# A change to a kernel

A Trainium2 kernel in raw Bass. Each change is traced through the code before it is run; then its result is given, and at the end why.

## The inputs

From the reference program:

~~~python
D_MODEL = 1024
BATCH = 1
SEQ = 256
DEPTH = 2
CHUNK = 64
Q_BLOCK = 128
N_A_LAYERS = DEPTH // 2
N_B_LAYERS = DEPTH - N_A_LAYERS
DIFF_HEAD_DIM = 64
DIFF_V_DIM = 2 * DIFF_HEAD_DIM
DIFF_HEADS = D_MODEL // DIFF_V_DIM
DIFF_WIDTH = DIFF_HEADS * DIFF_V_DIM
MLA_NOPE_DIM = 128
MLA_ROPE_DIM = 64
MLA_V_DIM = 128
MLA_HEADS = D_MODEL // MLA_V_DIM
MLA_Q_RANK = 384
MLA_KV_RANK = 256
ROPE_BASE = 10000.0
N_EXPERTS = 32
N_GROUPS = 8
TOP_K = 2
EXPERT_FF = 256
NORM_EPS = 1e-5
DEEPNORM_ALPHA = (2 * DEPTH) ** 0.25
DEEPNORM_BETA = (8 * DEPTH) ** -0.25
kernel_name = 'hybrid_diffattn_mla_moe_deepnorm'
_drawn_inputs = setup_inputs
def setup_inputs(seed: int = 0) -> dict:
    key = jax.random.key(seed)
    ks = jax.random.split(key, 19)
    d = D_MODEL
    def nrm(k, shape, scale):
        return jax.random.normal(k, shape, dtype=jnp.float32) * scale
    return {
        'x': nrm(ks[0], (BATCH, SEQ, d), 1.0),
        'diff_w_qkv': nrm(ks[1], (N_A_LAYERS, d, 3 * DIFF_WIDTH), d ** -0.5),
        'diff_lambda': nrm(ks[2], (N_A_LAYERS, 4, DIFF_HEAD_DIM), 0.1),
        'diff_subln_g': 1.0 + nrm(ks[3], (N_A_LAYERS, DIFF_V_DIM), 0.01),
        'diff_w_o': nrm(ks[4], (N_A_LAYERS, DIFF_WIDTH, d), DEEPNORM_BETA * DIFF_WIDTH ** -0.5),
        'mla_w_kv_a': nrm(ks[5], (d, MLA_KV_RANK + MLA_ROPE_DIM), d ** -0.5),
        'mla_kv_norm_g': 1.0 + nrm(ks[6], (MLA_KV_RANK,), 0.01),
        'mla_w_kv_b': nrm(ks[7], (MLA_KV_RANK, MLA_HEADS * (MLA_NOPE_DIM + MLA_V_DIM)), MLA_KV_RANK ** -0.5),
        'mla_w_q_a': nrm(ks[8], (N_B_LAYERS, d, MLA_Q_RANK), d ** -0.5),
        'mla_q_norm_g': 1.0 + nrm(ks[9], (N_B_LAYERS, MLA_Q_RANK), 0.01),
        'mla_w_q_b': nrm(ks[10], (N_B_LAYERS, MLA_Q_RANK, MLA_HEADS * (MLA_NOPE_DIM + MLA_ROPE_DIM)), MLA_Q_RANK ** -0.5),
        'mla_w_o': nrm(ks[11], (N_B_LAYERS, MLA_HEADS * MLA_V_DIM, d), DEEPNORM_BETA * (MLA_HEADS * MLA_V_DIM) ** -0.5),
        'router_w': nrm(ks[12], (d, N_EXPERTS), d ** -0.5),
        'router_b': nrm(ks[13], (N_EXPERTS,), 0.01),
        'moe_w_gate': nrm(ks[14], (DEPTH, N_EXPERTS, d, EXPERT_FF), d ** -0.5),
        'moe_w_up': nrm(ks[15], (DEPTH, N_EXPERTS, d, EXPERT_FF), d ** -0.5),
        'moe_w_down': nrm(ks[16], (DEPTH, N_EXPERTS, EXPERT_FF, d), DEEPNORM_BETA * EXPERT_FF ** -0.5),
        'ln_g': 1.0 + nrm(ks[17], (DEPTH, 2, d), 0.01),
        'ln_b': nrm(ks[18], (DEPTH, 2, d), 0.01),
    }
def setup_inputs(seed=0):
    import zlib
    import numpy as np
    out = dict(_drawn_inputs(seed))
    spreads = {}
    factors = {'diff_subln_g': 8.0, 'mla_kv_norm_g': 8.0, 'mla_q_norm_g': 8.0}
    for name, (base, spread) in spreads.items():
        noise = np.random.default_rng([zlib.crc32(name.encode()), seed]).standard_normal(out[name].shape)
        drawn = base * np.exp(spread * noise) if base else spread * noise
        out[name] = jnp.asarray(drawn.astype(out[name].dtype))
    for name, factor in factors.items():
        out[name] = (out[name] * factor).astype(out[name].dtype)
    return out
~~~

## The kernel

This version passes the check below. Parts that the changes do not touch are left out, as marked.

~~~python
import math
from contextlib import ExitStack
import numpy as np
import concourse.bass as bass
from concourse import mybir
F32 = mybir.dt.float32
F32R = mybir.dt.float32r
BF16 = mybir.dt.bfloat16
I32 = mybir.dt.int32
ALU = mybir.AluOpType
ACT = mybir.ActivationFunctionType
AX = mybir.AxisListType
P = 128
SEQ = 256
TT = SEQ // P
D = 1024
KD = D // P
# ... lines 18 to 21 left out
DH = 64
NOPE, ROPE, KVR, QR = 128, 64, 256, 384
LAMBDA_INIT = 0.8 - 0.6 * math.exp(-0.3 * 0)
MLA_SCALE = (NOPE + ROPE) ** -0.5
EXPERTS, GROUPS, FF = 32, 8, 256
PER_GROUP = EXPERTS // GROUPS
WIN = 64
PAIRS = EXPERTS // 2
SETS = PAIRS // 2 + 1
SLOTS = 3
KEY = 1024
NSLOT = 2 * SEQ
BLOCKS = NSLOT // WIN
# ... lines 35 to 45 stand in the diff
SCORE_BANKS = (0, 1, 6, 7)
SORT_BANKS = (0, 1, 3, 6, 7, 4, 5, 2)
QKV_COLS = (0, 2, 4, 1, 3, 5)
MOVED = (1, 2, 3, 4, 5, 6)
WO_SPLIT, LAST_SPLIT = (21, 24, 25, 28, 29, 30, 31, 32), (22, 23, 26, 27)
OUT_BANKS = (6, 7, 0, 1)
X_PARTS = (3, 4, 7, 8)
A_LO = 3
RAW_BANKS = ((4, 5, 2, 3), (4, 5, 6, 7))
ROW_BANK = (3, 7)
PART_BANK = ((0, 6), (0, 2))
LOGIT_BANK = 1
REST_BANK = (4, 6)
START_WAIT, FIRST_WAIT, NORM_WAIT, TOP_WAIT, SORT_WAIT = 14, 3, (11, 0), 6, 0
GU = KD * FF
DN = (FF // P) * D
SLOT = 4 * GU + 2 * DN
CONST = {}
_at = 0
for _name, _n in (("ident", P), ("ones", P), ("mask", 3 * P // 2), ("cos", TT * 32), ("sin", TT * 32),
                  ("ecol", PAIRS), ("bcol", BLOCKS * PAIRS), ("rowc", 1), ("w8", GROUPS), ("key", EXPERTS), ("fold", EXPERTS)):
# ... lines 67 to 71 left out
def expert(i, j):
    return 2 * i + (1 - j if swapped(i) else j)
def shape_constants():
# ... lines 75 to 91 left out
    pairs = np.arange(PAIRS)
# ... lines 93 to 115 left out
def build(nc, consts, x, diff_w_qkv, diff_lambda, diff_subln_g, diff_w_o, mla_w_kv_a, mla_kv_norm_g, mla_w_kv_b,
          mla_w_q_a, mla_q_norm_g, mla_w_q_b, mla_w_o, router_w, router_b, moe_w_gate, moe_w_up, moe_w_down,
          ln_g, ln_b, out):
    with ExitStack() as ctx:
# ... lines 120 to 127 left out
        ring, ring_r = zip(*(sb_and_rounded(f"ring{s}", [P, SLOT]) for s in range(SLOTS)))
# ... lines 129 to 173 left out
        def heads_of(g):
            first = 4 * (g // 6) + 2 * (g % 2)
            return slice(first, first + 2)
# ... lines 177 to 194 left out
        lg = [a.rearrange("p (c n) -> p c n", c=2) for a in (
            scratch[:, 0:768], scratch[:, 768:1536], ring[0][:, 10240:11008], ring[0][:, 11008:11776])]
        aT = [scratch[:, 1536:1920], ring[0][:, 11776:12160]]
# ... lines 198 to 200 left out
        kva = ring[1][:, 0:2560].rearrange("p (k n) -> p k n", k=KD)
        qa, qa_lo = (r[1][:, 2560:5632].rearrange("p (k n) -> p k n", k=KD) for r in (ring, ring_r))
# ... lines 203 to 205 left out
        qb, qb_lo = (r[1][:, 5632:10240].rearrange("p (k n) -> p k n", k=QR // P) for r in (ring, ring_r))
        kvb, kvb_lo = (r[2][:, 0:4096].rearrange("p (k n) -> p k n", k=KVR // P) for r in (ring, ring_r))
# ... lines 208 to 229 left out
        pT = [scratch[:, 768:1152], ring[2][:, 0:384]]
        gb = [a.rearrange("p (s n) -> p s n", s=2) for a in (
            ring[1][:, 10240:SLOT], work[:, 0:2048])]
# ... lines 233 to 249 left out
        act_s = h_sb = scratch[:, 256:512]
        hT = [scratch[:, a:a + 256].rearrange("p (k c) -> p k c", k=FF // P) for a in (768, 512)]
        window_start = scratch[:, 1792:1792 + EXPERTS]
        g_tmp = scratch[:, 1024:1280]
        y_lo = [work_r[:, 7680:8192], scratch_r[:, 1280:1792]]
        gate_col, gate_col_0, at_col = (small[:, a:a + 1] for a in (16, 17, 18))
        def slot_gu(s, j):
            a = j * 2 * GU
            return ring[s][:, a:a + 2 * GU].rearrange("p (u k f) -> p u k f", u=2, k=KD)
        def slot_pair(s):
            return ring[s][:, 0:4 * GU].rearrange("p (j u k f) -> p j u k f", j=2, u=2, k=KD)
        def slot_dn(s, j):
# ... lines 262 to 277 stand in the diff
        x_hi_ready, w_hi_ready, w_lo_ready, w_pool_ready = (
            sem(n) for n in ("x_hi_ready", "w_hi_ready", "w_lo_ready", "w_pool_ready"))
        ld_qkv = [None] + [sem(f"ld_qkv{c}") for c in range(1, 6)]
        ld_qkv0 = [sem(f"ld_qkv0_{q}") for q in range(3)]
        ld_kva, ld_qa, ld_qb, ld_kvb = ld_qkv[1:5]
        ld_gb, x_first, x_second = sem("ld_ln"), sem("x_scaled_first"), sem("x_scaled_second")
        def gb_loaded(l, half=2):
            return ld_gb, 32 * (3 * l + half + 1)
        def scaled(x_sem, l, half=2):
            return x_sem, 3 * l + half + 1
        cast_ready, lam_ready, lam_exp = (sem(n) for n in ("cast_ready", "lam_ready", "lam_exp"))
        totals = {"ps": 4, "sb": KD}
# ... lines 290 to 301 left out
        o_lo_ready, slope_ready = sem("o_lo_ready"), sem("slope_ready")
        wo_ps = sem("wo_ps")
        z_ready = sem("z_ready")
        totals = {"var": TT, "sd": TT, "rstd": TT, "norm": TT + 1}
        sems = {n: sem("ln_" + n) for n in totals}
        ln = [Phase(sems, totals, n) for n in range(4)]
        mq = {n: sem("mla_" + n) for n in (
            "x_act", "x_dve", "a_ps", "sd", "c_ready", "kr_rot", "ct_ps", "c_hi", "ct_sb", "w_hi", "w_lo", "qr_ps", "qr_raw", "rope_dve",
            "qr_rot_pool", "b_ps", "b_act", "b_dve", "qt_ps", "qt_sb", "krt_ps")}
        def g_parts(i):
            return 4 * i + max(0, (i - 1) // 2)
        totals = {"lg_ps": 4, "router_act": 3, "logit": TT + 1, "m_ready": 1, "cnt_sb": 1,
# ... lines 314 to 335 stand in the diff
        ov = [{n: sem(f"ov_{n}{l}") for n in names} for l in range(2)]
        out_done = sem("out_done")
        dve_chain, act_chain, pool_chain = sem("dve_chain"), sem("act_chain"), sem("pool_chain")
        def for_pairs_4_up(eng, body):
            with eng.Fori(0, (PAIRS - 4) // (2 * SLOTS)) as it:
                for j in range(2 * SLOTS):
                    body(it * (2 * SLOTS) + (4 + j), 4 + j)
        def for_sets(eng, body):
            with eng.Fori(0, SETS - 3) as it:
                body(it * 2 + 2, it + 1)
        def overflow_steps(eng, body):
            with eng.Fori(0, BLOCKS) as r:
                with eng.Fori(0, PAIRS) as i:
                    body(i, r, r * PAIRS + i)
        def overflows(eng, l):
            eng.wait_ge(*mo[l]("offs_ready", 1))
            n = eng.value_load(offs[0:1, EXPERTS:EXPERTS + 1], min_val=0, max_val=NSLOT)
            return n > WIN
        def routing():
            c, at_ = {}, 0
            for name, n in (("score", 64), ("sel", 64), ("beaten", 192), ("place", 64), ("gs", 16),
# ... lines 357 to 377 left out
        def _(sp):
# ... lines 379 to 382 left out
            for ld, rows in zip(ld_qkv0, (slice(0, 2), slice(2, 4), slice(4, KD))):
                sp.dma_start(qkv_chunk(ring, 0)[:, rows, :], wq[:, rows, 0:512]).then_inc(ld, 16)
            for c in range(1, 6):
                cols = slice(QKV_COLS[c] * 512, (QKV_COLS[c] + 1) * 512)
                sp.dma_start(qkv_chunk(ring, c), wq[:, :, cols]).then_inc(ld_qkv[c], 16)
                if c == 2:
                    sp.dma_start(cst[:, P:], consts[:, P:CONSTS]).then_inc(ld_cst, 16)
            def load_wo(w, at_):
                sp.dma_start(ring[2][:, at_:at_ + HEADS * D].rearrange("p (h n) -> p h n", h=HEADS),
                             w[0].rearrange("(h p) n -> p h n", p=P)).then_inc(ld_wo, 16)
            sp.wait_ge(qkv_ps, 4)
            load_wo(diff_w_o, wo_a)
# ... lines 395 to 401 stand in the diff
                for j in experts:
                    sp.dma_start(down_of(i, j), moe_w_down[l, expert(i, j)].rearrange("(p k) n -> p k n", p=P))\
                      .then_inc(rings[l][s]["dn"], 16)
            def load_pair(l, i, s):
                load_gate_up(l, i, s)
                load_down(l, i, s)
            def load_ln(l):
                for i, w in enumerate((ln_g, ln_b)):
                    sp.dma_start(gb[l][:, i, :], w[l, 1].partition_broadcast(P)).then_inc(ld_gb, 16)
            def moe(l):
                def reload(i, s):
                    sp.wait_ge(*mo[l]("gu_ps", i - 2))
                    load_gate_up(l, i, s)
                    sp.wait_ge(*mo[l]("y_ps", i - 2))
                    load_down(l, i, s)
                def both_experts(w, i):
                    return w[l, 2 * i:2 * i + 2]
                sp.wait_ge(*mo[l]("offs_ready", 1))
                for r, row in enumerate(gb_rows):
# ... lines 421 to 468 stand in the diff
                load_gate_up(l, i, s, (0,))
                for part, ks in enumerate(slice(a, b) for a, b in zip((0,) + LAST_UP_PARTS, LAST_UP_PARTS)):
                    sp.dma_start(slot_pair(s)[:, :, 1, ks, :],
                                 both_experts(moe_w_up, i).rearrange("e (p k) f -> p e k f", k=KD)[:, :, ks, :])\
                      .then_inc((*last_up, rings[l][s]["up"])[part], 16)
                sp.wait_ge(*mo[l]("y_ps", i - 2))
                for c, cols in enumerate(LAST_DOWN_COLS):
                    for j in range(2):
                        sp.dma_start(slot_dn(s, j)[:, :, cols], moe_w_down[l, expert(i, j)]
                                     .rearrange("(p k) n -> p k n", p=P)[:, :, cols])\
                          .then_inc((*last_down, rings[l][s]["dn"])[c], 16)
            def overflow(l, more):
                with sp.If(more):
                    sp.wait_ge(*mo[l]("y_ps", PAIRS + 1))
                    def step(i, r, n):
                        sp.wait_ge(ov[l]["free"], n + 1)
                        for j in range(2):
                            for u, w in enumerate((moe_w_gate, moe_w_up)):
                                sp.dma_start(slot_gu(0, j)[:, u, :, :],
                                             w[l, i * 2 + j].rearrange("(p k) f -> p k f", k=KD))\
                                  .then_inc(ov[l]["w"], 16)
                            sp.dma_start(slot_dn(0, j), moe_w_down[l, i * 2 + j].rearrange("(p k) n -> p k n", p=P))\
                              .then_inc(ov[l]["w"], 16)
                    overflow_steps(sp, step)
                    sp.wait_ge(ov[l]["y_ps"], PAIRS * BLOCKS)
            sp.wait_ge(qkv_ps, 12)
            load_gate_up(0, 0, 0)
            load_gate_up(0, 1, 1, experts=(1,))
            load_down(0, 1, 1)
            sp.wait_ge(*at[0]("o_ps", HEADS))
            load_down(0, 0, 0)
            sp.wait_ge(wo_ps, 4)
            load_gate_up(0, 1, 1, experts=(0,))
# ... lines 502 to 504 left out
            sp.wait_ge(*mo[0]("gu_ps", 14))
            sp.dma_start(qa, mla_w_q_a[0].rearrange("(p k) n -> p k n", k=KD)).then_inc(ld_qa, 16)
            sp.dma_start(kva, mla_w_kv_a.rearrange("(p k) n -> p k n", k=KD)).then_inc(ld_kva, 16)
            sp.wait_ge(*mo[0]("y_ps", 14))
            load_ln(0)
            sp.dma_start(qb, mla_w_q_b[0].rearrange("(k p) n -> p k n", p=P)).then_inc(ld_qb, 16)
            sp.wait_ge(*mo[0]("y_ps", 15))
# ... lines 512 to 518 left out
            load_gate_up(1, 1, 1)
            sp.wait_ge(wo_ps, 8)
            load_down(1, 1, 1)
# ... lines 522 to 524 left out
            sp.wait_ge(*mo[1]("xg_ready", 2 * PAIRS - 2))
# ... lines 526 to 533 left out
        def _(pe):
# ... lines 535 to 539 left out
            def row_product(l):
                pe.wait_ge(z_ready, TT * l + 1)
                mm(psum[:, ROW_BANK[l], 0:2 * EXPERTS], ones, routing()["rows"], True, True).then_inc(mo[l]["lg_ps"], 1)
# ... lines 543 to 552 left out
            def products(dst, lhsT, rhs, first, last):
                (a_hi, a_lo), (b_hi, b_lo) = lhsT, rhs
                mm(dst, a_hi, b_hi, first, False)
                mm(dst, a_hi, b_lo, False, False)
                return mm(dst, a_lo, b_hi, False, last)
            def diff_attention():
# ... lines 559 to 564 left out
                for q in range(4):
                    def first_products(w, src, first, last):
                        for m in range(4):
                            for k in (2 * q, 2 * q + 1):
                                done = mm(psum[:, m, 0:SEQ], w[:, k, m * P:(m + 1) * P], src[:, k, :],
                                          first and k == 0, last and k == KD - 1)
# ... lines 571 to 590 left out
                def project_values(c, t, half):
                    if half == 0:
# ... lines 593 to 595 left out
                    for k in range(4 * half, 4 * half + 4):
                        last = products(psum[:, 6 + t, :], (xT_r[:, k, tok], x_lo[:, k, tok]),
                                        (w_hi[:, c % 2, k, :], qkv_chunk(ring_r, c)[:, k, :]), k == 0, k == KD - 1)
                    if half:
# ... lines 600 to 715 left out
            def mla_attention():
# ... lines 717 to 761 left out
                def group(g):
# ... lines 763 to 782 left out
                    else:
                        t, half = (g - 8) // 2, (g - 8) % 2
                        tok = slice(t * P, (t + 1) * P)
                        for k in range(KVR // P):
                            last = products(psum[:, B_BANKS[g], :], (ckvT[:, k, tok], ckv_lo[:, k, tok]),
                                            [w[:, k, 4 * half:4 * half + 4, NOPE:] for w in kv_w],
# ... lines 789 to 811 left out
                def scores(first):
                    heads = (first, first + 1)
                    if first >= 4:
                        pe.wait_ge(*s("e_ready", 2 * (first - 2)))
# ... lines 816 to 819 left out
                    for h, bank in zip(heads, banks):
                        mm(bank[:, 0:P], qnT[:, h, 0:P], knT[:, h, 0:P], False, False)
                        mm(bank[:, P:3 * P], qnT[:, h, P:SEQ], knT[:, h, :], False, False)
                    for h, bank, r in zip(heads, banks, rows):
                        mm(bank[:, 0:P], qr[r, h, 0:P], krT2[r, 0:P], False, False)
                    for h, bank, r in zip(heads, banks, rows):
# ... lines 826 to 879 left out
            def moe(l):
                m = mo[l]
                for t in range(TT):
                    pe.wait_ge(z_ready, TT * l + t + 1)
                    for half in range(2):
                        for k in range(4):
                            last = pe.transpose(psum[:, RAW_BANKS[l][2 * t + half], k * P:(k + 1) * P],
                                                xs[:, t, 4 * half + k::KD], ident)
                        last.then_inc(xt[2 * l + 1]["ps"], 1)
                def parts(t):
# ... lines 890 to 908 left out
                parts(0)
                pe.wait_ge(*x_copied(2 * l + 1))
                parts(1)
# ... lines 912 to 940 left out
                def sort(t, k):
                    for half, part in enumerate((tok_hi[t][:, k::KD], tok_lo[t][:, k * P:(k + 1) * P])):
                        last = mm(psum[:, SORT_BANKS[k], :], part, onehot_r[:, t, :],
                                  t == 0 and half == 0, t == TT - 1 and half == 1)
# ... lines 945 to 950 left out
                        if SORT_BANKS[k] == REST_BANK[1]:
                            pe.wait_ge(*m("lo_ready", TT))
                        sort(t, k)
                pe.wait_ge(*m("offs_ready", 1))
                for t in range(TT):
                    sort(t, KD - 1)
                def rows(t):
                    pe.wait_ge(*m("diag_ready", 4 * (t + 1)))
                    mm(psum[:, t, :], ones, diag[:, t, :, :].rearrange("p q n -> p (q n)"), True, True)\
                      .then_inc(m["row_ps"], 1)
                def gate_or_up(u, i, ks=range(KD)):
                    for k in ks:
# ... lines 963 to 969 stand in the diff
                    for k in range(KD):
                        for j in range(2):
                            last = mm(psum[j * WIN:(j + 1) * WIN, 6, :], xg[:, k, j * WIN:(j + 1) * WIN],
                                      slot_gu(s, j)[:, :, k, :], k == 0, k == KD - 1)
                    return last
                def transpose_h():
                    for k in range(FF // P):
                        last = pe.transpose(psum[:, 7, k * P:(k + 1) * P], h_sb[:, k::FF // P], ident)
                    return last
                def down_cols(i, b, cols, bank, opens, closes):
                    for k in range(FF // P):
                        for j in range(2):
                            last = mm(psum[j * WIN:(j + 1) * WIN, bank, 0:cols.stop - cols.start],
                                      hT[b][:, k, j * WIN:(j + 1) * WIN], down_of(i, j)[:, k, cols], opens and k == 0,
                                      closes and k == FF // P - 1)
# ... lines 985 to 987 left out
                def down(i, c):
# ... lines 989 to 991 left out
                    down_half(i, i % 2, c, i % 2 == 1 or i == 0, i % 2 == 0 or i == PAIRS - 1)\
                        .then_inc(m[("y0_ps", "y_ps")[c]], 1)
# ... lines 994 to 996 left out
                def scale_rows(half):
                    pe.wait_ge(*gb_loaded(l, 1))
                    for r, bank in zip((half, 2 + half), GB_BANKS[half]):
                        last = mm(psum[:, bank, :], ones[32 * r:32 * r + 1, :], gb_rows[r], True, True)
                    last.then_inc(m["gb_ps"], 1)
                def combine(n, c):
                    if n == 0:
                        for t in range(TT):
                            pe.wait_ge(*scaled((x_first, x_second)[t], l, c))
                    pe.wait_ge(*m("g_ready", n + 1))
                    pe.wait_ge(*m("y_act", 2 * n + c + 1))
                    pe.wait_ge(*m("y_dve", 2 * n + c + 1))
                    if n == 0:
                        pe.wait_ge(*m("row_sb_a", TT))
                        pe.wait_ge(*m("row_sb_d", TT))
# ... lines 1012 to 1026 stand in the diff
                        pe.wait_ge(*m("h_ready", i + 1))
                        if not first:
                            pe.wait_ge(*m("ht_sb", i))
# ... lines 1030 to 1045 stand in the diff
                                if part < len(last_up):
                                    pe.wait_ge(last_up[part], 16 * (l + 1))
                                else:
                                    pe.wait_ge(*rings[l][s]("up", up_loads(i, s)))
# ... lines 1050 to 1059 stand in the diff
                            rows(1)
                        elif i == PAIRS - 1:
                            combine(SETS - 2, 0)
                            transpose()
                            combine(SETS - 2, 1)
                    else:
                        pe.wait_ge(*rings[l][s]("up", up_loads(i, s)))
                        gate_and_up(s).then_inc(m["gu_ps"], 1)
                    if i == 1:
                        for t in range(TT):
                            pe.wait_ge(*scaled((x_first, x_second)[t], l, 0))
                        scale_rows(1)
                        transpose()
                    elif 1 < i <= FIRST_SPLIT:
                        combine((i - 1) // 2, 1 - i % 2)
                        transpose()
                    elif FIRST_SPLIT < i < PAIRS - 1:
                        down(i - 1, 1)
                        transpose()
# ... lines 1079 to 1087 stand in the diff
                        if first:
                            scale_rows(0)
                        elif i == 1:
                            combine(0, 0)
                    else:
                        pe.wait_ge(*m("y_act", i + 1))
                        pe.wait_ge(*m("y_dve", i + 1))
                        for n, cols in enumerate(LAST_DOWN_COLS):
                            if n < len(last_down):
                                pe.wait_ge(last_down[n], 32 * (l + 1))
                            else:
                                pe.wait_ge(*rings[l][s]("dn", down_loads(i, s)))
# ... lines 1100 to 1106 stand in the diff
                    pe.wait_ge(*m("y_act", 2 * SETS + 1))
                    pe.wait_ge(*m("y_dve", 2 * SETS + 1))
                    pe.sem_inc(o["free"], 1)
                    def step(i, r, n):
                        pe.wait_ge(o["w"], n * 96 + 96)
                        pe.wait_ge(o["xg"], n * 2 + 2)
                        gate_or_up(0, 0)
                        gate_or_up(1, 0).then_inc(o["gu"], 1)
                        pe.wait_ge(o["h"], n + 1)
                        transpose_h().then_inc(o["ht_ps"], 1)
                        pe.wait_ge(o["ht_sb"], n + 1)
                        down_half(0, 0, 0, True, True)
                        down_half(0, 0, 1, True, True).then_inc(o["y_ps"], 1)
# ... lines 1120 to 1131 left out
                with pe.Else():
                    pe.wait_ge(*m("g_ready", SETS))
                    for n, cols in enumerate(LAST_DOWN_COLS):
                        pe.wait_ge(*m("y_act", 2 * SETS - 1 + n))
                        pe.wait_ge(*m("y_dve", 2 * SETS - 1 + n))
                        c, at_ = divmod(cols.start, 512)
# ... lines 1138 to 1149 left out
        def _(act):
# ... lines 1151 to 1161 left out
            def wo_upper(w, heads):
                for h in heads:
                    act.copy(wo_hi(w, h), wo(ring, w, h)).then_inc(w_hi_ready, 1)
# ... lines 1165 to 1176 left out
            def diff_attention():
                for q in range(4):
# ... lines 1179 to 1181 left out
                    act.wait_ge(ld_qkv0[min(q, 2)], 16)
                    act.copy(w_hi[:, 0, rows, :], qkv_chunk(ring, 0)[:, rows, :]).then_inc(w_hi_ready, 1)
                def move(g):
# ... lines 1185 to 1188 left out
                    elif kind == 1:
# ... lines 1190 to 1193 left out
                def upper(c, ms):
                    for m in ms:
# ... lines 1196 to 1199 left out
                        act.copy(w_hi[:, c % 2, :, cols], qkv_chunk(ring, c)[:, :, cols]).then_inc(w_hi_ready, 1)
# ... lines 1201 to 1296 left out
            def mla_attention():
                act_xt(2)
                def upper_parts(ld, parts):
                    act.wait_ge(ld, 32)
                    for w, hi, lo in parts:
# ... lines 1302 to 1325 left out
                def move(g):
# ... lines 1327 to 1331 left out
                    elif g < 8:
# ... lines 1333 to 1377 left out
            def moe(l):
                m, n = mo[l], 2 * l
                def raw_copy(t, half):
                    act.wait_ge(*xt[n + 1]("ps", 2 * t + half + 1))
                    return act.copy(xT[:, 4 * half:4 * half + 4, t * P:(t + 1) * P],
                                    psum[:, RAW_BANKS[l][2 * t + half], :].rearrange("p (k t) -> p k t", k=4))
# ... lines 1384 to 1418 left out
                def half(c):
                    return y_hi[:, c * 512:(c + 1) * 512]
                def upper_first(c, ready):
                    act.activation(half(c), psum[:, 4 + c, :], ACT.Copy, scale=gate_col_0).then_inc(ready, 1)
                def upper(n, c, pairs):
                    act.wait_ge(*m(("y0_ps", "y_ps")[c], pairs))
                    act.wait_ge(*m("c_ps", n * 2 + (c - 1)))
                    act.copy(half(c), psum[:, 4 + c, :]).then_inc(m["y_act"], 1)
                def silu(i, first=False):
                    act.wait_ge(*m("gu_ps", i + 1))
                    if not first:
                        act.wait_ge(*m("ht_ps", i))
                    act.activation(act_s, psum[:, 6, 0:FF], ACT.Silu).then_inc(m["s_ready"], 1)
                def transposed(i, b, opening=False):
                    act.wait_ge(*m("ht_ps", i + 1))
                    if not opening:
                        act.wait_ge(*m("y_ps", i - 1))
                    act.copy(hT[b], psum[:, 7, 0:FF].rearrange("p (k c) -> p k c", k=2)).then_inc(m["ht_sb"], 1)
# ... lines 1437 to 1443 left out
                for c in range(2):
                    act.wait_ge(*m(("y0_ps", "y_ps")[c], 1))
# ... lines 1446 to 1456 left out
                i, n = PAIRS - 2, SETS - 2
# ... lines 1458 to 1463 left out
                act.wait_ge(*m("y0_ps", PAIRS))
                act.wait_ge(*m("c_ps", 2 * (SETS - 1)))
                act.copy(half(0), psum[:, 4, :]).then_inc(m["y_act"], 1)
                for k, cols in enumerate(LAST_DOWN_COLS[1:]):
                    act.wait_ge(*m("y_ps", PAIRS + k))
                    act.copy(y_hi[:, cols], psum[:, LAST_DOWN_BANKS[1 + k], 0:cols.stop - cols.start]).then_inc(m["y_act"], 1)
                with act.If(overflows(act, l)):
                    o = ov[l]
                    def step(i, r, n):
                        act.wait_ge(o["gu"], n + 1)
                        act.activation(act_s, psum[:, 6, 0:FF], ACT.Silu).then_inc(o["s"], 1)
                        act.wait_ge(o["ht_ps"], n + 1)
                        act.copy(hT[0], psum[:, 7, 0:FF].rearrange("p (k c) -> p k c", k=2)).then_inc(o["ht_sb"], 1)
                        act.wait_ge(o["y_ps"], n + 1)
# ... lines 1478 to 1498 left out
        def _(dve):
# ... lines 1500 to 1511 left out
            def wo_lower(l, w, heads):
                for h in heads:
                    dve.wait_ge(w_hi_ready, WO_SPLIT[h] if l == 0 else 32 + h - 3)
                    dve.tensor_tensor(wo(ring_r, w, h), wo(ring, w, h), wo_hi(w, h), ALU.subtract)\
# ... lines 1516 to 1547 left out
            def raw_layer_norm(l, ready):
                n, m, c = 2 * l, mo[l], routing()
# ... lines 1550 to 1579 left out
            def sum_statistics(n):
                def part(t, c):
                    dve.wait_ge(*mo[n // 2]("sum_ps", 2 * c + t + 1))
# ... lines 1583 to 1618 left out
            def scale_shift_half(l, half):
                cols = slice(half * 512, (half + 1) * 512)
                g, b = GB_BANKS[half]
                dve.wait_ge(*mo[l]("gb_ps", half + 1))
# ... lines 1623 to 1637 left out
            def diff_attention():
                for q in range(4):
# ... lines 1640 to 1644 left out
                    dve.tensor_tensor(qkv_chunk(ring_r, 0)[:, rows, :], qkv_chunk(ring, 0)[:, rows, :],
                                      w_hi[:, 0, rows, :], ALU.subtract).then_inc(w_lo_ready, 1)
                def move(g):
# ... lines 1648 to 1651 left out
                    elif kind == 1:
# ... lines 1653 to 1658 left out
                def lower(c, ms):
                    for m in ms:
                        dve.wait_ge(w_hi_ready, LAST_SPLIT[m] if c == 5 else 4 * c + m + 1)
                        cols = slice(m * P, (m + 1) * P)
                        dve.tensor_tensor(qkv_chunk(ring_r, c)[:, :, cols], qkv_chunk(ring, c)[:, :, cols],
# ... lines 1664 to 1769 left out
            def mla_attention():
# ... lines 1771 to 1799 left out
                def move(g):
# ... lines 1801 to 1805 left out
                    elif g < 8:
# ... lines 1807 to 1867 left out
            def moe(l):
                m = mo[l]
# ... lines 1870 to 1881 left out
                quad, place, two = (c[n].rearrange("p (g e) -> p g e", e=PER_GROUP) for n in ("sel", "place", "two"))
# ... lines 1883 to 1892 left out
                chain(dve.tensor_reduce(place, beaten, AX.X, ALU.add))
                chain(dve.scalar_tensor_tensor(out=two, in0=place, scalar=2.0, in1=quad, op0=ALU.is_lt, op1=ALU.mult))
# ... lines 1895 to 1901 left out
                dve.scalar_tensor_tensor(out=c["chosen"].rearrange("p t (g e) -> p (t g) e", e=PER_GROUP), in0=place,
                                         scalar=2.0, in1=in_group, op0=ALU.is_lt, op1=ALU.mult).then_inc(m["m_ready"], 1)
                for j in range(2):
                    last = dve.scalar_tensor_tensor(
                        out=c["oh"][:, j * both:(j + 1) * both].rearrange("p (g e) -> p g e", e=PER_GROUP), in0=place,
# ... lines 1907 to 1968 left out
                def matched(first, second, at_, part):
                    dve.scalar_tensor_tensor(out=first, in0=key_row[:, 0, :], scalar=at_, in1=gate_row[:, 0, :],
# ... lines 1971 to 1979 left out
                def weights(i):
                    part, n = m("g_part", g_parts(i))
                    both_pairs = i % 2 == 0 and i > 0
                    if i > 0:
                        dve.wait_ge(*m("h_ready", i))
# ... lines 1985 to 1989 left out
                def pick(n):
                    dve.wait_ge(*m("g_part", g_parts(min(2 * n + 1, PAIRS))))
# ... lines 1992 to 2009 left out
                def hidden(i):
                    dve.wait_ge(*m("s_ready", i + 1))
                    up = psum[:, 6, FF:2 * FF]
                    if i == 0:
                        dve.tensor_tensor(h_sb, up, act_s, ALU.mult).then_inc(m["h_ready"], 1)
                    else:
                        dve.wait_ge(*m("g_part", g_parts(i + 1)))
                        dve.scalar_tensor_tensor(out=h_sb, in0=up, scalar=gate_col, in1=act_s, op0=ALU.mult,
                                                 op1=ALU.mult).then_inc(m["h_ready"], 1)
                def odd_pair(i):
# ... lines 2020 to 2024 left out
                    if i in (1, PAIRS - 1):
# ... lines 2026 to 2028 left out
                    if i == PAIRS - 1:
# ... lines 2030 to 2049 left out
                for i in range(1, PAIRS, 2):
# ... lines 2051 to 2053 left out
                    if i + 1 < PAIRS:
# ... lines 2055 to 2062 left out
                with dve.If(more_windows):
# ... lines 2064 to 2067 left out
                    def step(i, r, n):
                        dve.wait_ge(o["free"], n + 1)
                        dve.wait_ge(o["s"], n + 1)
                        dve.tensor_tensor(h_sb, psum[:, 6, FF:2 * FF], act_s, ALU.mult).then_inc(o["h"], 1)
                        for j in range(2):
                            rows = slice(j * WIN, (j + 1) * WIN)
                            dve.tensor_tensor(at_col[rows, :], bcol_of[rows, bass.ds(r * PAIRS + i, 1)],
# ... lines 2075 to 2096 left out
        def _(pool):
# ... lines 2098 to 2104 left out
            def split_wo():
                pool.wait_ge(ld_wo, 32)
                for h in range(4):
                    chain(pool.tensor_copy(wo_hi(wo_b, h), wo(ring, wo_b, h)))
                    pool.tensor_tensor(wo(ring_r, wo_b, h), wo(ring, wo_b, h), wo_hi(wo_b, h), ALU.subtract)\
# ... lines 2110 to 2119 left out
            def moe(l):
                m = mo[l]
# ... lines 2122 to 2126 left out
                def first_windows(done, ks):
                    pool.wait_ge(*m("sort_act", done))
                    pool.wait_ge(*m("sort_dve", done))
                    for j, a in enumerate(first_starts):
                        pool.tensor_copy(xg[:, ks, j * WIN:(j + 1) * WIN], xsT[:, ks, bass.ds(a, WIN)])\
                            .then_inc(m["xg0_ready"], 1)
                for done, ks in ((2, slice(0, 4)), (3, slice(4, 6)), (4, slice(6, KD))):
                    first_windows(done, ks)
# ... lines 2135 to 2141 left out
                def pair(i, n):
                    pool.wait_ge(*m("gu_ps", i))
                    windows(i, swapped(n), m["xg_ready"])
                pool.wait_ge(*m("gu_ps", 1))
                windows(1, False, m["xg_ready"])
                pair(2, 2)
                pair(3, 3)
                for_pairs_4_up(pool, pair)
                with pool.If(overflows(pool, l)):
                    pool.wait_ge(*m("gu_ps", PAIRS))
# ... lines 2152 to 2155 left out
                    pool.wait_ge(ov[l]["xg"], 2 * PAIRS * BLOCKS)
# ... lines 2157 to 2206 left out
            pool.wait_ge(*mo[0]("gu_ps", PAIRS))
# ... lines 2208 to 2228 left out
INPUTS = ["x", "diff_w_qkv", "diff_lambda", "diff_subln_g", "diff_w_o", "mla_w_kv_a", "mla_kv_norm_g", "mla_w_kv_b",
          "mla_w_q_a", "mla_q_norm_g", "mla_w_q_b", "mla_w_o", "router_w", "router_b", "moe_w_gate", "moe_w_up",
          "moe_w_down", "ln_g", "ln_b"]
# ... lines 2232 to 2244 left out
~~~

## The check

Each version is built for the chip and then run in the instruction-level simulator with its race detector on. The run must end, and the outputs must be finite and agree with the reference within bounds. A version can fail by a data race, a semaphore race, a deadlock, NaN or inf, wrong values, a read of memory that it has not written, or a refusal by the build. The simulator fills memory that was never written with NaN and refuses most reads of bytes that still belong to an earlier tile.

## Change 1, to the kernel above

~~~diff
--- before.py
+++ after.py
@@ -35,11 +35,11 @@
 BIG = 1e30
 LOADED_TURNS = 4
 FIRST_SPLIT = 5
-FIRST_JOINT = 5
+FIRST_STANDARD = 7
 GB_BANKS = ((2, 3), (1, 3))
 LAST_DOWN_COLS = (slice(0, 512), slice(512, 768), slice(768, 1024))
 LAST_DOWN_BANKS = (4, 5, 6)
-GATE_PARTS = (2, 5, 8)
+GATE_PARTS = (4, 8)
 LAST_UP_PARTS = (3, 6, 8)
 RESIDUAL_PAIRS = (4, 6, 8, 10)
 B_BANKS = (4, 5, 0, 1, 6, 7, 4, 5, 2, 3, 5, 4)
@@ -262,16 +262,19 @@
             a = 4 * GU + j * DN
             return ring[s][:, a:a + DN].rearrange("p (k n) -> p k n", k=FF // P)
         spare = work[:, KD * XW + D:KD * XW + D + GU]
-        first_gate, first_down = ring[0][:, 0:GU], ring[0][:, 4 * GU:4 * GU + DN]
-        moved_gates = {(3, 0): spare, (4, 0): first_down}
-        def gate_of(i, j):
-            if (i, j) in moved_gates:
-                return moved_gates[i, j].rearrange("p (k f) -> p k f", k=KD)
-            return slot_gu(i % SLOTS, j)[:, 0, :, :]
+        def place(i, u, j):
+            s, n = i % SLOTS, 2 * u + j
+            if SLOTS <= i < FIRST_STANDARD:
+                if n == 0 and i == SLOTS:
+                    return spare
+                s, n = ((i - 1) % SLOTS, 5) if n == 0 else (s, n - 1)
+            u, j = divmod(n, 2)
+            a = 4 * GU + j * DN if u == 2 else (2 * j + u) * GU
+            return ring[s][:, a:a + GU]
+        def gate_or_up_of(u, i, j):
+            return place(i, u, j).rearrange("p (k f) -> p k f", k=KD)
         def down_of(i, j):
-            if (i, j) == (3, 0):
-                return first_gate.rearrange("p (k n) -> p k n", k=FF // P)
-            return slot_dn(i % SLOTS, j)
+            return place(i, 2, j).rearrange("p (k n) -> p k n", k=FF // P)
         ld_x, ld_wo, ld_rw = sem("ld_x"), sem("ld_wo"), sem("ld_router")
         SCALES = 6
         ld_ident, ld_cst, ld_scales, ld_small = sem("ld_ident"), sem("ld_cst"), sem("ld_scales"), sem("ld_small")
@@ -314,22 +317,23 @@
                   "rank_ps": 2, "offs_ready": 1,
                   "pool_prep": 1, "hi_ready": TT, "lo_ps": TT, "lo_ready": TT, "hot_ready": TT, "key_ready": 1, "sort_ps": KD, "sort_act": KD // 2,
                   "sort_dve": KD // 2, "gb_ps": 2, "diag_ready": 4 * TT, "row_ps": TT, "row_sb_a": TT, "row_sb_d": TT,
-                  "xg0_ready": 6, "gate_ps": len(GATE_PARTS) + FIRST_JOINT, "xg_ready": 2 * PAIRS - 2, "gu_ps": PAIRS, "s_ready": PAIRS, "h_ready": PAIRS, "ht_ps": PAIRS,
+                  "xg0_ready": 6, "gate_ps": len(GATE_PARTS) + FIRST_STANDARD - 1, "xg_ready": 2 * PAIRS - 2, "gu_ps": PAIRS, "s_ready": PAIRS, "h_ready": PAIRS, "ht_ps": PAIRS,
                   "ht_sb": PAIRS, "y0_ps": PAIRS, "y_ps": PAIRS + 1, "y_act": 2 * SETS + 1, "y_dve": 2 * SETS + 1, "g_part": g_parts(PAIRS),
                   "g_ready": SETS, "c_ps": 2 * (SETS - 1), "sum_ps": 2 * TT}
         sems = {n: sem("moe_" + n) for n in totals}
         mo = [Phase(sems, totals, l) for l in range(2)]
         sems = [{n: sem(f"ring_{n}{s}") for n in ("gate", "up", "dn")} for s in range(SLOTS)]
         last_down = [sem(f"last_down{n}") for n in range(len(LAST_DOWN_COLS) - 1)]
-        ld_moved = dict(zip(("gate3", "down3", "gate4"), ld_qkv0))
+        ld_spare = ld_qkv0[0]
         last_up = [sem(f"last_up{n}") for n in range(len(LAST_UP_PARTS) - 1)]
         def gate_loads(i, s):
             parts = len(GATE_PARTS) - 2 if s == 0 and i >= SLOTS else 0
-            return 32 * len(range(s, i + 1, SLOTS)) + 16 * parts - (16 if s == 1 and i >= 4 else 0)
+            return 32 * len(range(s, i + 1, SLOTS)) + 16 * parts
         def down_loads(i, s):
-            return 32 * len(range(s, i + 1, SLOTS))
+            return 32 * len(range(s, i + 1, SLOTS)) + (16 if s == 0 and i >= SLOTS else 0)
         def up_loads(i, s):
-            return 32 * len(range(s, i + 1, SLOTS)) - (16 if i == PAIRS - 1 and i % SLOTS == s else 0)
+            parts = len(GATE_PARTS) - 1 if s == 0 and i >= SLOTS else 0
+            return 32 * len(range(s, i + 1, SLOTS)) + 16 * parts - (16 if i == PAIRS - 1 and i % SLOTS == s else 0)
         rings = [[Phase(sems[s], {"gate": gate_loads(PAIRS - 1, s), "up": up_loads(PAIRS - 1, s), "dn": down_loads(PAIRS - 1, s)}, l)
                   for s in range(SLOTS)] for l in range(2)]
         names = ("w", "xg", "gu", "s", "h", "ht_ps", "ht_sb", "y_ps", "y_act", "y_dve", "g_part", "g", "free")
@@ -395,7 +399,7 @@
             def load_gate_up(l, i, s, which=(0, 1), experts=(0, 1)):
                 for u in which:
                     for j in experts:
-                        sp.dma_start(slot_gu(s, j)[:, 1, :, :] if u else gate_of(i, j),
+                        sp.dma_start(gate_or_up_of(u, i, j),
                                      (moe_w_gate, moe_w_up)[u][l, expert(i, j)]
                                      .rearrange("(p k) f -> p k f", k=KD)).then_inc(rings[l][s][("gate", "up")[u]], 16)
             def load_down(l, i, s, experts=(0, 1)):
@@ -421,48 +425,56 @@
                     w, cols = (ln_g, ln_b)[r // 2], slice(r % 2 * 512, (r % 2 + 1) * 512)
                     sp.dma_start(row, w[l, 0, cols].rearrange("(a n) -> a n", a=1)).then_inc(ld_gb, 16)
                 sp.wait_ge(*mo[l]("sort_ps", KD))
-                sp.dma_start(gate_of(3, 0), moe_w_gate[l, expert(3, 0)].rearrange("(p k) f -> p k f", k=KD))\
-                  .then_inc(ld_moved["gate3"], 16)
+                sp.dma_start(gate_or_up_of(0, 3, 0), moe_w_gate[l, expert(3, 0)].rearrange("(p k) f -> p k f", k=KD))\
+                  .then_inc(ld_spare, 16)
                 for part, ks in enumerate(slice(a, b) for a, b in zip((0,) + GATE_PARTS, GATE_PARTS)):
                     sp.wait_ge(*mo[l]("gate_ps", part + 1))
-                    sp.dma_start(gate_of(3, 1)[:, ks, :],
-                                 moe_w_gate[l, expert(3, 1)].rearrange("(p k) f -> p k f", k=KD)[:, ks, :])\
-                      .then_inc(rings[l][0]["gate"], 16)
-                def load_half_up(i, s, half):
-                    ks = slice(half * KD // 2, (half + 1) * KD // 2)
-                    sp.dma_start(slot_pair(s)[:, :, 1, ks, :],
-                                 both_experts(moe_w_up, i).rearrange("e (p k) f -> p e k f", k=KD)[:, :, ks, :])\
-                      .then_inc(rings[l][s]["up"], 16)
-                parts = len(GATE_PARTS)
-                sp.wait_ge(*mo[l]("gate_ps", parts + 1))
-                load_half_up(3, 0, 0)
+                    for u, j, name, w in ((0, 1, "gate", moe_w_gate), (1, 0, "up", moe_w_up)):
+                        sp.dma_start(gate_or_up_of(u, 3, j)[:, ks, :],
+                                     w[l, expert(3, j)].rearrange("(p k) f -> p k f", k=KD)[:, ks, :])\
+                          .then_inc(rings[l][0][name], 16)
                 sp.wait_ge(*mo[l]("gu_ps", 1))
-                load_half_up(3, 0, 1)
-                sp.dma_start(down_of(3, 0), moe_w_down[l, expert(3, 0)].rearrange("(p k) n -> p k n", p=P))\
-                  .then_inc(ld_moved["down3"], 16)
+                load_gate_up(l, 3, 0, (1,), (1,))
+                load_down(l, 3, 0, (0,))
                 for n, done in enumerate(("y0_ps", "y_ps")):
                     cols = slice(n * D // 2, (n + 1) * D // 2)
                     sp.wait_ge(*mo[l](done, 1))
                     sp.dma_start(down_of(3, 1)[:, :, cols],
                                  moe_w_down[l, expert(3, 1)].rearrange("(p k) n -> p k n", p=P)[:, :, cols])\
                       .then_inc(rings[l][0]["dn"], 16)
-                sp.dma_start(gate_of(4, 0), moe_w_gate[l, expert(4, 0)].rearrange("(p k) f -> p k f", k=KD))\
-                  .then_inc(ld_moved["gate4"], 16)
-                for i in range(SLOTS + 1, SLOTS + FIRST_JOINT):
+                parts = len(GATE_PARTS)
+                load_gate_up(l, 4, 1, (0,), (0,))
+                for i in range(SLOTS + 1, FIRST_STANDARD):
                     s = i % SLOTS
-                    sp.wait_ge(*mo[l]("gate_ps", parts + i - SLOTS + 1))
-                    load_gate_up(l, i, s, (0,), (1,) if i in (4, 6) else (0, 1))
+                    sp.wait_ge(*mo[l]("gate_ps", parts + i - SLOTS))
+                    load_gate_up(l, i, s, (0,), (1,))
+                    if i < 2 * SLOTS:
+                        load_gate_up(l, i, s, (1,), (0,))
+                        sp.wait_ge(*mo[l]("gu_ps", i - 2))
+                        load_gate_up(l, i, s, (1,), (1,))
+                        load_down(l, i, s, (0,))
+                        sp.wait_ge(*mo[l]("y_ps", i - 2))
+                        load_down(l, i, s, (1,))
+                    else:
+                        sp.wait_ge(*mo[l]("gu_ps", i - 2))
+                        load_gate_up(l, i, s, (1,))
+                        sp.wait_ge(*mo[l]("y_ps", i - 2))
+                        load_down(l, i, s)
+                    if i + 1 < FIRST_STANDARD:
+                        load_gate_up(l, i + 1, (i + 1) % SLOTS, (0,), (0,))
+                for i in range(FIRST_STANDARD, FIRST_STANDARD + SLOTS):
+                    s = i % SLOTS
+                    sp.wait_ge(*mo[l]("gate_ps", parts + i - SLOTS))
+                    load_gate_up(l, i, s, (0,), (0,))
                     sp.wait_ge(*mo[l]("gu_ps", i - 2))
-                    load_gate_up(l, i, s, (1,))
+                    load_gate_up(l, i, s, (0,), (1,))
+                    load_gate_up(l, i, s, (1,), (0,))
                     sp.wait_ge(*mo[l]("y_ps", i - 2))
-                    if i == 6:
-                        load_gate_up(l, i, s, (0,), (0,))
-                        load_down(l, i, s, (1,))
-                        sp.wait_ge(*mo[l]("gate_ps", parts + 4 + 1))
-                        load_down(l, i, s, (0,))
-                    else:
-                        load_down(l, i, s)
-                for i in range(SLOTS + FIRST_JOINT, PAIRS - 1):
+                    load_gate_up(l, i, s, (1,), (1,))
+                    load_down(l, i, s, (0,))
+                    sp.wait_ge(*mo[l]("gate_ps", parts + min(i - 2, FIRST_STANDARD - 1)))
+                    load_down(l, i, s, (1,))
+                for i in range(FIRST_STANDARD + SLOTS, PAIRS - 1):
                     reload(i, i % SLOTS)
                 i, s = PAIRS - 1, (PAIRS - 1) % SLOTS
                 sp.wait_ge(*mo[l]("gu_ps", i - 2))
@@ -963,7 +975,7 @@
                         for j in range(2):
                             last = mm(psum[j * WIN:(j + 1) * WIN, 6, u * FF:(u + 1) * FF],
                                       xg[:, k, j * WIN:(j + 1) * WIN],
-                                      (slot_gu(i % SLOTS, j)[:, 1, :, :] if u else gate_of(i, j))[:, k, :],
+                                      gate_or_up_of(u, i, j)[:, k, :],
                                       k == 0, k == KD - 1)
                     return last
                 def gate_and_up(s):
@@ -1012,15 +1024,29 @@
                     for t in range(TT):
                         last = add_rows(t, c, pick_r, n == 0)
                     last.then_inc(m["c_ps"], 1)
+                def landed(i):
+                    s = i % SLOTS
+                    pe.wait_ge(*rings[l][s]("gate", gate_loads(i, s)))
+                    pe.wait_ge(*rings[l][s]("up", up_loads(i, s)))
+                    pe.wait_ge(*rings[l][s]("dn", down_loads(i, s)))
                 def pair(i, waits_for_up=True):
                     s, first = i % SLOTS, i == 0
                     if first:
                         pe.wait_ge(*m("xg0_ready", 2))
                     else:
                         pe.wait_ge(*m("xg_ready", i * 2))
-                    pe.wait_ge(*rings[l][s]("gate", gate_loads(i, s)))
-                    if i in (3, 4):
-                        pe.wait_ge(ld_moved[f"gate{i}"], 16 * (l + 2))
+                    if first:
+                        landed(0)
+                        landed(1)
+                    elif i == 1:
+                        landed(2)
+                    elif i == 2:
+                        pe.wait_ge(*rings[l][0]("gate", gate_loads(3, 0)))
+                    elif i == 3:
+                        pe.wait_ge(ld_spare, 16 * (l + 2))
+                        landed(3)
+                    else:
+                        pe.wait_ge(*rings[l][s]("gate", gate_loads(i, s)))
                     if not first:
                         pe.wait_ge(*m("h_ready", i))
                     def transpose():
@@ -1030,16 +1056,14 @@
                         transpose_h().then_inc(m["ht_ps"], 1)
                     if waits_for_up:
                         if first:
-                            gate_or_up(0, i, range(2)).then_inc(m["gate_ps"], 1)
-                            gate_or_up(0, i, range(2, 4))
+                            gate_or_up(0, i, range(4)).then_inc(m["gate_ps"], 1)
                             pe.wait_ge(*m("xg0_ready", 4))
-                            gate_or_up(0, i, range(4, 5)).then_inc(m["gate_ps"], 1)
-                            gate_or_up(0, i, range(5, 6))
+                            gate_or_up(0, i, range(4, 6))
                             pe.wait_ge(*m("xg0_ready", 6))
                             gate_or_up(0, i, range(6, KD)).then_inc(m["gate_ps"], 1)
                         else:
                             last = gate_or_up(0, i)
-                            if i < FIRST_JOINT:
+                            if i < FIRST_STANDARD:
                                 last.then_inc(m["gate_ps"], 1)
                         if i == PAIRS - 1:
                             for part, (a, b) in enumerate(zip((0,) + LAST_UP_PARTS, LAST_UP_PARTS)):
@@ -1050,10 +1074,9 @@
                                 last = gate_or_up(1, i, range(a, b))
                             last.then_inc(m["gu_ps"], 1)
                         else:
-                            pe.wait_ge(*rings[l][s]("up", up_loads(i, s)))
-                            if first:
-                                gate_or_up(1, i, range(KD // 2)).then_inc(m["gate_ps"], 1)
-                            gate_or_up(1, i, range(KD // 2 if first else 0, KD)).then_inc(m["gu_ps"], 1)
+                            if i > SLOTS:
+                                pe.wait_ge(*rings[l][s]("up", up_loads(i, s)))
+                            gate_or_up(1, i).then_inc(m["gu_ps"], 1)
                         if first:
                             rows(0)
                             transpose()
@@ -1079,9 +1102,8 @@
                         combine((i - 1) // 2, 1 - i % 2)
                     pe.wait_ge(*m("ht_sb", i + 1))
                     if i < PAIRS - 1:
-                        pe.wait_ge(*rings[l][s]("dn", down_loads(i, s)))
-                        if i == 3:
-                            pe.wait_ge(ld_moved["down3"], 16 * (l + 2))
+                        if i > SLOTS:
+                            pe.wait_ge(*rings[l][s]("dn", down_loads(i, s)))
                         down(i, 0)
                         if i < FIRST_SPLIT or i == PAIRS - 2:
                             down(i, 1)
@@ -1100,7 +1122,7 @@
                             down_cols(i, i % 2, cols, LAST_DOWN_BANKS[n], True, True).then_inc(m["y_ps" if n else "y0_ps"], 1)
                 more_windows = overflows(pe, l)
                 for i in range(PAIRS):
-                    pair(i, i < FIRST_JOINT or i > LOADED_TURNS * SLOTS)
+                    pair(i, i < FIRST_STANDARD or i > LOADED_TURNS * SLOTS)
                 with pe.If(more_windows):
                     o = ov[l]
                     pe.wait_ge(*m("g_ready", SETS))
~~~

### Trace

1. Inventory, in diff order.
- `FIRST_JOINT` 5 becomes `FIRST_STANDARD` 7; `GATE_PARTS` becomes (4, 8).
- `place(i, u, j)` replaces `gate_of` and the moved tables: ring slots 0..2 and `spare`.
- `gate_ps` total, `gate_loads`, `down_loads`, `up_loads` change; `ld_spare = ld_qkv0[0]` replaces three semaphores.
- SP: `load_gate_up` addressing, then the load order and waits for pairs 3..9.
- PE: `gate_or_up` operand; new `landed`; waits at the head of `pair`; two gate parts in pair 0; `up`/`dn` waits only for `i > SLOTS`; split at 7.

2. Layout. GU = 8*256 = 2048 and DN = 2*1024 = 2048, so one 2048-column region can hold any item. Region n: 0 at 0, 1 at 2GU, 2 at GU, 3 at 3GU, 4 at 4GU, 5 at 4GU+DN = 10240. Pairs 0..2 and 7..15 put item n in region n, agreeing with `slot_gu` and `slot_dn`. Pairs 3..6 put item n in region n-1 and gate0 elsewhere: pair 3 `spare`, pair 4 slot 0 region 5, pair 5 slot 1 region 5, pair 6 slot 2 region 5. `down_of` keeps `k=FF // P`, giving [128, 2, 1024]; gates and ups use `k=KD`. Shapes match their DMAs. The DVE's `place` is a local of its own `moe`, so the helper is not rebound.

3. `gate_ps` values. Pair 0 increments after k 0..3 (1) and after k 6..7 (2). Pairs 1..6 give 3..8. Total `2 + 7 - 1` = 8, matching.

4. Pair 3 overwrites slot 0. Part 0 waits for 1, then writes k 0..3 of gate1(3) into region 0 (gate0 of pair 0) and of up0(3) into region 1 (gate1 of pair 0). `gate_or_up(0, i, range(4))` read exactly those k of both experts. Part 1 waits for 2. After `gu_ps` 1, up1(3) goes into region 2 and down0(3) into region 3, both old ups. After `y0_ps` and `y_ps` 1, the halves of down1(3) go into region 4 (down0 of pair 0), column halves in the order that `down(0, c)` frees them. gate0(4) enters region 5 after `y_ps` 1. TensorE matmuls complete in program order, so an increment on the last covers the earlier reads.

5. Pairs 4 and 5. Pair 4: `gate_ps` 3 is pair 1's gates; gate1(4) and up0(4) land on regions 0 and 1. `gu_ps` 2 frees regions 2 and 3; `y_ps` 2 frees 4 and 5, where down1(4) and gate0(5) go. Pair 5 repeats this with 4, 3, 3, and gate0(6) takes slot 2 region 5 after pair 2's down. No overlap with a live item.

6. Pair 6 finds slot 0 already shifted. `gate_ps` 5 (pair 3) frees region 0 for gate1(6); `gu_ps` 4 frees regions 1 and 2; `y_ps` 4 frees 3 and 4. Region 5, possibly still gate0(4), is not written.

7. Back to standard, pair 7 in slot 1. `gate_ps` 6 is pair 4: gate0(7) over gate1(4). `gu_ps` 5: gate1(7) over up0(4), up0(7) over up1(4). `y_ps` 5: up1(7) over down0(4), down0(7) over down1(4). down1(7) would destroy gate0(5); the wait is 2 + min(5, 6) = 7, which is pair 5's gates. Pair 8: `gate_ps` 7, then 2 + 6 = 8 for gate0(6). Pair 9: 8, and gate0(4) is long finished. Pair 10 uses `reload`, with `gu_ps` 8 and `y_ps` 8 for pair 7. All old readers are covered.

8. Load counts.
- Gate slot 0: 32 for pair 0; pair 3 has two parts of gate1 = 32, gate0 being on `ld_spare`: 64. `gate_loads(3, 0)` = 64 + 0. Pair 6 gives 96.
- Gate slot 1: gate0(4) and gate1(4) both count: 64, and the old minus 16 is rightly gone.
- Up slot 0: 32 + two up0 parts 32 + up1 16 = 80; the formula gives 64 + 16. Pair 15 issues only one final part there: 192 + 16 - 16 = 192, equal to 32 + 48 + 96 + 16.
- Down slot 0: 32 + 16 + 32 = 80 = 64 + 16.
- `ld_spare`: 16 from the qkv load, then 16 a layer; the wait is `16 * (l + 2)`.

9. Could an early preload satisfy an older wait on a shared semaphore? The Trainium skill's DMA page warns that two DMAs in flight on one semaphore can mix their partial increments. gate0(4) increments slot 1's gate after `y_ps` 1, but pair 1's wait stands in `landed(1)` at pair 0's head. up0(3) increments after `gate_ps` 1, later than `landed(0)`. up0(4) needs `gate_ps` 3, also later than `landed(1)`. gate0(5) follows `y_ps` 2 and up0(5) follows `gate_ps` 4, both after `landed(2)` at pair 1. gate0(6) needs `y_ps` 3; pair 2's head already waited for slot 0 gate 64.

10. `landed(3)` waits for gate 64 again, while gate0(6) may be incrementing towards 80. Are different increments able to meet it? gate0(6) is issued only after `y_ps` 3, which PE signals after its own wait for 64 at pair 2. Hence the first 64 precede every new increment, and the second wait adds no uncertain edge. Pair 6's up and down loads wait for `gu_ps` 4 and `y_ps` 4, after `landed(3)`. Pairs 7 to 9 touch their gate semaphores only after `gate_ps` 6, 7, 8, hence after pair 4, 5, 6's waits.

11. Removed waits. Pairs 0..3 no longer wait for `up` and `dn` in place; `landed(0)`, `landed(1)`, `landed(2)`, `landed(3)` precede the reads on the same engine. gate0(3) has `ld_spare`. Pairs 4..6 keep all three through `i > SLOTS` and the final `else`. Pairs 7..12 wait for gate at the head and up before `gate_and_up(s)`.

12. Deadlock. `landed(0)` needs pair 1 loaded: SP's waits for those are attention events such as `wo_ps` 4 and 8, all before MoE. `landed(2)` needs pair 2's load, whose lines are left out; SP's `moe` is printed in full from pair 3 on and does not hold it. Pair 2's head needs gate1(3), issued after `gate_ps` 2. `landed(3)` needs nothing beyond `y_ps` 1. Pair 4 needs `y_ps` 2 at most, pair 5 `y_ps` 3, pair 6 `y_ps` 4. Pair 7 needs `y_ps` 5, given within pair 4, and `gate_ps` 7. Pair 8 needs `y_ps` 6, given by `down(5, 1)` inside pair 6, and `gate_ps` 8 there too. No cycle.

13. Values. Pair 0's gate order is still k 0..7, with `xg0_ready` 2, 4, 6 before k 0..3, 4..5, 6..7. Each gate or up group closes before the next opens on the same partitions of bank 6. Pair 3's up formerly used natural order beside a gate by `expert(3, j)`, so `expert` is consistent there. `gb[0]` in slot 1 from 10240 is loaded after `y_ps` 14, pair 13's down, the last tenant. `qa` and `kva` still follow `gu_ps` 14.

14. Weighing. No fault was found. The riskiest access is down1(7) over gate0(5), closed by `parts + min(i - 2, FIRST_STANDARD - 1)`; the riskiest wait is the repeated gate 64, closed by pair 2's earlier wait. Doubt remains over omitted lines and over how strictly the detector treats step 10. The forecast is a pass.

Verdict before the run: it passes the check (chance of passing: 82 in 100).

### Result

The version passed the check. It also gave the right result on a Trainium2 chip.

## Why change 1 passed

A near version failed with a data race:

~~~text
RaceCondition: Single-core race (core 0)
WRITE(ring0) without proper synchronization with prior op READ(ring0) which is PE instruction #972, but this WRITE is only synchronized with PE instructions through #971. The current op is SDMA packets on HWDGE queue of SP (qSPDynamicHW) engines 0,1,2,3,4,5,6,7,8,9,10,11,12,13,14,15 (#58 on engine 0).
Prior Instruction I-1684 :  PE Matmult out=[dt.float32@psum_set+3328:[[4096, 64], [1, 256]]] in=[dt.float32@ring0_set+4096:[[12288, 128], [1, 256]], dt.float32@work_set+4096:[[8192, 128], [1, 64]]] start_tensor_calc=True stop_tensor_calc=False tile_size=(128, 64) tile_position=(0, 0) 
[cut]
~~~

From that version to this one:

~~~diff
--- before.py
+++ after.py
@@ -449,10 +449,16 @@
                     sp.wait_ge(*mo[l]("gate_ps", parts + i - SLOTS))
                     load_gate_up(l, i, s, (0,), (1,))
-                    load_gate_up(l, i, s, (1,), (0,))
-                    sp.wait_ge(*mo[l]("gu_ps", i - 2))
-                    load_gate_up(l, i, s, (1,), (1,))
-                    load_down(l, i, s, (0,))
-                    sp.wait_ge(*mo[l]("y_ps", i - 2))
-                    load_down(l, i, s, (1,))
+                    if i < 2 * SLOTS:
+                        load_gate_up(l, i, s, (1,), (0,))
+                        sp.wait_ge(*mo[l]("gu_ps", i - 2))
+                        load_gate_up(l, i, s, (1,), (1,))
+                        load_down(l, i, s, (0,))
+                        sp.wait_ge(*mo[l]("y_ps", i - 2))
+                        load_down(l, i, s, (1,))
+                    else:
+                        sp.wait_ge(*mo[l]("gu_ps", i - 2))
+                        load_gate_up(l, i, s, (1,))
+                        sp.wait_ge(*mo[l]("y_ps", i - 2))
+                        load_down(l, i, s)
                     if i + 1 < FIRST_STANDARD:
                         load_gate_up(l, i + 1, (i + 1) % SLOTS, (0,), (0,))
~~~

The easiest place to break was pair 6, the first load into a slot that `place` has already shifted. In slot 0, `up0(6)` goes to region 1, at column 2*GU = 4096, where `up0(3)` lives. `gate_ps` 5 covers only pair 3's gate matmuls; the up matmuls end at `gu_ps` 4. The printed kernel branches on `if i < 2 * SLOTS:`, and for i = 6 runs `sp.wait_ge(*mo[l]("gu_ps", i - 2))` before `load_gate_up(l, i, s, (1,))`. Pairs 4 and 5 may load `up0` early, because region 1 of their slots still holds a gate of pair 1 or 2.

The near version issued `load_gate_up(l, i, s, (1,), (0,))` for pair 6 before that wait. Its message fits: the read is `ring0_set+4096`, and output `psum_set+3328` = 6*512 + 256 is the up half of bank 6 for expert slot 0. The write was ordered only through PE #971, likely pair 3's last gate matmul, with #972 likely the first up matmul. The deciding rule comes from the code and message: before SP reloads a ring region here, its wait must cover TensorE's last read of the bytes now in the region.

The trace in hindsight. The forecast was right. Step 6 decided it: "`gu_ps` 4 frees regions 1 and 2", the order the near version lacked for region 1, though step 14 ranked `down1(7)` as riskier.

Step 12 is false in "`landed(0)` needs pair 1 loaded": `landed(0)` waits for pair 0's loads, and `landed(1)` beside it for pair 1's. The cycle check is unaffected.

The region map, the semaphore totals (`gate_ps` 8; slot 0 gate 64, up 80 and 192, down 80) and `gate_ps` 7 and 8 before `down1(7)` and `down1(8)` recount correctly.

Step 12 on pair 2's load and step 13 on `expert`, whose `swapped` is not printed, rested on left-out lines. The pass settles both for this version, and the detector's view of the repeated wait in step 10; the chip gave the right result.

To carry over. When a buffer layout is shifted for some pairs, check each reload against the item that actually occupies the region: the first reload of an already shifted slot may need a later wait (here up matmuls, not gates) than the reload before it.
